# A change to a kernel

A Trainium2 kernel in Tile. Each change is traced through the code before it is run; then its result is given, and at the end why.

## The inputs

From the reference program:

~~~python
D_MODEL = 1024
BATCH = 1
SEQ = 256
DEPTH = 2
D_MIX = D_MODEL
SSD_INNER = D_MODEL // 2
SSD_HEAD_DIM = 64
SSD_HEADS = SSD_INNER // SSD_HEAD_DIM
SSD_GROUPS = 2
SSD_HEADS_PER_GROUP = SSD_HEADS // SSD_GROUPS
SSD_STATE = 64
SSD_CONV = 4
SSD_CHUNK = 128
SSD_CONV_DIM = SSD_INNER + 2 * SSD_GROUPS * SSD_STATE
DT_MIN = 0.001
DT_MAX = 0.1
MLA_HEADS = 4
MLA_Q_RANK = D_MODEL // 4
MLA_KV_RANK = D_MODEL // 8
MLA_NOPE = 64
MLA_ROPE = 32
MLA_V = 64
MLA_OUT = MLA_HEADS * MLA_V
MLA_SCALE = (MLA_NOPE + MLA_ROPE) ** -0.5
MLA_Q_BLOCK = 128
ROPE_THETA = 10000.0
GM_GROUPS = 4
GM_GROUP_DIM = 64
GM_WIDTH = GM_GROUPS * GM_GROUP_DIM
GM_CHUNK = 128
IN_SIZES = (SSD_INNER, SSD_INNER, SSD_GROUPS * SSD_STATE, SSD_GROUPS * SSD_STATE, SSD_HEADS,
            MLA_Q_RANK, MLA_KV_RANK, MLA_ROPE, GM_WIDTH, GM_WIDTH)
D_IN = sum(IN_SIZES)
D_FF = 2816
N_EXPERTS = 8
TOP_K = 2
DN_ALPHA = (2 * DEPTH) ** 0.25
DN_BETA = (8 * DEPTH) ** -0.25
LN_EPS = 1e-5
RMS_EPS = 1e-6
def setup_inputs(seed=0):
    out = dict(first_inputs(seed))
    for name, value in second_inputs(seed + 1).items():
        if name != "x":
            out[name + "_2"] = value
    return out
def setup_inputs(seed=0):
    import zlib
    import numpy as np
    out = dict(_drawn_inputs(seed))
    spreads = {}
    factors = {'ssd_conv_b': 3.813,
     'ssd_d': 4.956,
     'ssd_norm_w': 4.964,
     'mla_q_norm': 8.0,
     'mla_kv_norm': 8.0,
     'gm_ln_g': 8.0,
     'gm_ln_b': 8.0,
     'b_mod_2': 3.017,
     'norm_mix_2': 8.0,
     'moba_q_norm_2': 8.0,
     'moba_k_norm_2': 8.0,
     'moba_out_norm_2': 8.0,
     'diff_q_norm_2': 8.0,
     'diff_k_norm_2': 8.0,
     'diff_lambda_2': 4.617,
     'diff_subln_2': 8.0,
     'norm_ffn_2': 7.094}
    for name, (base, spread) in spreads.items():
        noise = np.random.default_rng([zlib.crc32(name.encode()), seed]).standard_normal(out[name].shape)
        drawn = base * np.exp(spread * noise) if base else spread * noise
        out[name] = __import__('jax').numpy.asarray(drawn.astype(out[name].dtype))
    for name, factor in factors.items():
        out[name] = (out[name] * factor).astype(out[name].dtype)
    return out
~~~

## The kernel

This version passes the check below. Parts that the changes do not touch are left out, as marked.

~~~python
import math
from contextlib import ExitStack, contextmanager
import numpy as np
import concourse.bass as bass
import concourse.tile as tile
from concourse import mybir
from concourse._compat import with_exitstack
F32 = mybir.dt.float32
F32R = mybir.dt.float32r
BF16 = mybir.dt.bfloat16
I32 = mybir.dt.int32
ACT = mybir.ActivationFunctionType
ALU = mybir.AluOpType
AX = mybir.AxisListType
PSUM = bass.MemoryType.PSUM
D = 1024
KD = 8
T = 256
FF = 2816
NE = 8
EPS_LN = 1e-5
EPS = 1e-6
ALPHA = (2 * 2) ** 0.25
MLA_SCALE = 96 ** -0.5
NEG = -1.0e30
C_ID, C_LE, C_LT, C_NEG, C_RT, C_COS, C_SIN, C_INV, C_IOTA, C_TIE, C_END = np.cumsum(
# ... lines 27 to 49 left out
class _Net:
    def __init__(self, ctx, tc, a, out):
        self.tc, self.nc, self.a, self.out = tc, tc.nc, a, out
        self.pools = {}
        self.ctx = ctx
        for name, bufs in (("const", 1), ("raw", 5), ("hi", 5), ("lo", 5), ("x", 3), ("h", 1),
                           ("t", 32), ("macc", 1), ("gate", 2), ("col", 10)):
            self.pools[name] = ctx.enter_context(tc.tile_pool(name=name, bufs=bufs))
        self.pp = ctx.enter_context(tc.tile_pool(name="ps", bufs=4, space=PSUM))
        self.pa = ctx.enter_context(tc.tile_pool(name="pa", bufs=4, space=PSUM))
        self.n = 0
    def tl(self, pool, shape, dt=F32, tag=None, bufs=None):
        self.n += 1
        kw = {} if bufs is None else {"bufs": bufs}
        return self.pools[pool].tile(shape, dt, name=f"{pool}{self.n}", tag=tag or pool, **kw)
    def sc(self, shape, dt=F32):
        b = int(np.prod(shape[1:])) * (2 if dt == BF16 else 4)
        pool = "t" if b <= 128 else "sh" if b <= 512 else "s1" if b <= 1088 else "s2" if b <= 2048 else "s4" if b <= 4096 else "s8"
        return self.tl(pool, shape, dt)
    @contextmanager
    def phase(self, **sizes):
        saved = dict(self.pools)
        with ExitStack() as st:
            for name, bufs in sizes.items():
                self.pools[name] = st.enter_context(self.tc.tile_pool(name=name, bufs=bufs))
            yield
        self.pools = saved
    def ps(self, shape=(128, 512), dt=F32):
        self.n += 1
        return self.pp.tile(list(shape), dt, name=f"ps{self.n}", tag="ps")
    def acc(self):
        self.n += 1
        return self.pa.tile([128, 512], F32, name=f"pa{self.n}", tag="pa")
    def raw(self, src):
        k, n = src.shape[1], src.shape[2]
        t = self.tl("raw", [128, 2048])
        v = t[:, :k * n].rearrange("p (k n) -> p k n", k=k)
        self.nc.sync.dma_start(out=v, in_=src)
        return v
    def split(self, v):
        k, n = v.shape[1], v.shape[2]
        H, L = [], []
        for z in range(0, k, k // 2):
            m = k // 2
            h = self.tl("hi", [128, 1024], F32R)[:, :m * n].rearrange("p (k n) -> p k n", k=m)
            l = self.tl("lo", [128, 1024], F32R)[:, :m * n].rearrange("p (k n) -> p k n", k=m)
            self.nc.scalar.copy(h, v[:, z:z + m])
            self.nc.vector.tensor_tensor(l, v[:, z:z + m], h.bitcast(F32), ALU.subtract)
            H += [h[:, j] for j in range(m)]
            L += [l[:, j] for j in range(m)]
        return H, L
    def wcol(self, w, c0, n=256):
        return self.split(self.raw(w.rearrange("(k p) n -> p k n", p=128)[:, :, c0:c0 + n]))
    def wrow(self, w, r0):
        return self.split(self.raw(w.rearrange("(k p) n -> p k n", p=128)[:, r0:r0 + 2, :]))
    def mm3(self, out, a, b, start, stop):
        mm = self.nc.tensor.matmul
        mm(out, lhsT=a[0], rhs=b[0], start=start, stop=False)
        mm(out, lhsT=a[0], rhs=b[1], start=False, stop=False)
        mm(out, lhsT=a[1], rhs=b[0], start=False, stop=stop)
    def mm(self, out, lhsT, rhs, start=True, stop=True):
        self.nc.tensor.matmul(out, lhsT=lhsT, rhs=rhs, start=start, stop=stop)
    def tr(self, out, in_):
        p = in_.shape[0]
        self.nc.tensor.transpose(out, in_, self.ident[:p, :p])
    def rsqrt(self, v, n):
        V = self.nc.vector
# ... lines 117 to 120 left out
        for _ in range(3):
# ... lines 122 to 127 left out
            y2 = self.sc([128, n])
            V.scalar_tensor_tensor(y2, u, 1.5, y, ALU.subtract, ALU.mult)
            y = y2
        return y
    def evac_split(self, ps, hi, lo, A=None, B=None, f32=None):
        S, V = self.nc.scalar, self.nc.vector
        if A is None:
            S.copy(hi, ps)
            V.tensor_tensor(lo, ps, hi.bitcast(F32), ALU.subtract)
            return
        if B is None:
            for j in range(2):
                S.activation(hi[:, j], ps[:, j], ACT.Copy, scale=A[j])
                V.scalar_tensor_tensor(lo[:, j], ps[:, j], A[j], hi[:, j].bitcast(F32), ALU.mult, ALU.subtract)
            return
        f = f32 if f32 is not None else self.sc([128, 2, ps.shape[2]])
        S.activation(f[:, 0], ps[:, 0], ACT.Identity, bias=B[0], scale=A[0])
        V.tensor_scalar(f[:, 1], ps[:, 1], A[1], B[1], ALU.mult, ALU.add)
        S.copy(hi, f)
        V.tensor_tensor(lo, f, hi.bitcast(F32), ALU.subtract)
    def mod_src(self, key):
        l, s, name = key
        a = self.a
        j = {"shift": 0, "scale": 1, "gate": 2}[name]
        if l < 2:
            return a["ada_w"][l, s], a["ada_b"][l, s], j, 0
        return a["w_mod_2"][l - 2], a["b_mod_2"][l - 2], 3 * s + j, KD
    def mod_start(self, keys):
        self.modq = [k for k in keys if self.wanted is None or k in self.wanted]
        self.modpos = 0
    def fill(self, n):
        nc = self.nc
        V = nc.vector
        for _ in range(n):
            if not self.modq:
                return
            key = self.modq[0]
# ... lines 165 to 202 left out
                    V.scalar_tensor_tensor(c, p[:, 0:KD], 1.0 if name == "scale" else 0.0, bc, ALU.add, ALU.add)
                    self.mods[key] = c
    def mod(self, l, s, name):
        assert (l, s, name) in self.mods, (l, s, name)
        return self.mods[(l, s, name)]
    def setup(self):
        nc, a = self.nc, self.a
        S, V = nc.scalar, nc.vector
        cr = self.tl("const", [16, 128], tag="cr")
        S.dma_start(out=cr[0:8], in_=a["c"].rearrange("b (k p) -> (b k) p", p=128))
        S.dma_start(out=cr[8:16], in_=a["c_2"].rearrange("b (k p) -> (b k) p", p=128))
# ... lines 214 to 231 left out
        def stack(tag, names, eng):
            r = self.sc([128, 128])
            q = 0
            for name in names:
                ap = a[name]
                n = int(np.prod(ap.shape)) // 128
                lead = " ".join("abc"[:len(ap.shape) - 1])
                eng.dma_start(out=r[q:q + n], in_=ap.rearrange(f"{lead} (k p) -> ({lead} k) p", p=128))
                self.off[name] = q
                q += n
            return r, q
        def columns(tag, r, q):
            p = self.ps()
            self.tr(p[:, 0:q], r[:q])
            c = self.tl("const", [128, q], tag=tag)
            V.tensor_copy(c, p[:, 0:q])
            return c
# ... lines 249 to 267 left out
        self.maskb = self.tl("const", [128, 384], BF16, tag="maskb")
# ... lines 269 to 280 left out
    def lam_init(l):
        return 0.8 - 0.6 * math.exp(-0.3 * l)
    def c1(self, name, row):
        q = self.off[name] + row * KD
        return self.col1[:, q:q + KD]
    def rows(self, ap, n):
        t = self.sc([128, n])
        self.nc.gpsimd.dma_start(out=t, in_=ap.partition_broadcast(128))
        return t
    def load_x(self, src):
        x = self.tl("x", [128, 2, D])
        v = src.rearrange("(t p) d -> t p d", p=128)
        for t in range(2):
            self.nc.sync.dma_start(out=x[:, t], in_=v[t])
        return x
    def layer_norm(self, xr):
        V = self.nc.vector
        xn = self.tl("x", [128, 2, D])
# ... lines 299 to 309 left out
    def rms_rows(self, x):
        S, V = self.nc.scalar, self.nc.vector
        xn = self.tl("x", [128, 2, D])
        for t in range(2):
            ss = self.sc([128, 1])
            S.activation(xn[:, t], x[:, t], ACT.Square, accum_out=ss)
            v = self.sc([128, 1])
            V.tensor_scalar(v, ss, 1.0 / D, EPS, ALU.mult, ALU.add)
            r = self.rsqrt(v, 1)
            V.tensor_scalar(xn[:, t], x[:, t], r, None, ALU.mult)
        return xn
    def affine(self, xn, g, b):
        V = self.nc.vector
        x = self.tl("x", [128, 2, D])
        gb = self.tl("raw", [128, 2048])
        for r, row in enumerate((g, b)):
            self.nc.sync.dma_start(out=gb[:, r * D:(r + 1) * D], in_=row.partition_broadcast(128))
        for t in range(2):
            V.tensor_tensor(x[:, t], xn[:, t], gb[:, 0:D], ALU.mult)
            V.tensor_tensor(x[:, t], x[:, t], gb[:, D:], ALU.add)
        return x
    def make_h(self, xn, A, B, keep=False):
        hi = self.tl("h", [128, KD, T], F32R, tag="hh")
        lo = self.tl("h", [128, KD, T], F32R, tag="hl")
        f32 = self.tl("s8", [128, KD, T], tag="xeh", bufs=1) if keep else None
        for q in range(4):
            p = self.ps((128, 2, T))
            for t in range(2):
                for j in range(2):
                    k = 2 * q + j
                    self.tr(p[:, j, t * 128:(t + 1) * 128], xn[:, t, k * 128:(k + 1) * 128])
            s = slice(2 * q, 2 * q + 2)
            self.evac_split(p, hi[:, s], lo[:, s], [A[:, 2 * q + j:2 * q + j + 1] for j in range(2)],
                            [B[:, 2 * q + j:2 * q + j + 1] for j in range(2)], None if f32 is None else f32[:, s])
        return (hi, lo, f32) if keep else (hi, lo)
    def ab(self, l, s, g=None, b=None):
        V = self.nc.vector
        sc, sh = self.mod(l, s, "scale"), self.mod(l, s, "shift")
        if g is None:
            return sc, sh
        A = self.tl("col", [128, KD])
        V.tensor_tensor(A, sc, g, ALU.mult)
        if b is None:
            return A, sh
        B = self.tl("col", [128, KD])
        V.tensor_tensor(B, sc, b, ALU.mult)
        V.tensor_tensor(B, B, sh, ALU.add)
        return A, B
    def resid_ln(self, get, x, gate):
        V = self.nc.vector
        xr = self.tl("x", [128, 2, D])
        for t in range(2):
            for h in range(2):
                s = slice(h * 512, (h + 1) * 512)
                V.tensor_tensor(xr[:, t, s], get(t, h), gate[:, s], ALU.mult)
            V.scalar_tensor_tensor(xr[:, t], x[:, t], ALPHA, xr[:, t], ALU.mult, ALU.add)
        return self.layer_norm(xr)
    def resid(self, get, x, gate):
        V = self.nc.vector
        xr = self.tl("x", [128, 2, D])
        for t in range(2):
            for h in range(2):
                s = slice(h * 512, (h + 1) * 512)
                V.tensor_tensor(xr[:, t, s], get(t, h), gate[:, s], ALU.mult)
            V.tensor_tensor(xr[:, t], x[:, t], xr[:, t], ALU.add)
        return xr
    def proj_nat(self, h, w, c0):
        W = self.wcol(w, c0)
        p = self.ps((128, 2, 256))
        for t in range(2):
            for k in range(KD):
                s = slice(t * 128, (t + 1) * 128)
                self.mm3(p[:, t], (h[0][:, k, s], h[1][:, k, s]), (W[0][k], W[1][k]), k == 0, k == KD - 1)
        return p
    def proj_tr(self, h, W, j, out):
        for k in range(KD):
            s = slice(j * 128, (j + 1) * 128)
            self.mm3(out, (W[0][k][:, s], W[1][k][:, s]), (h[0][:, k], h[1][:, k]), k == 0, k == KD - 1)
    def down(self, accs, blocks):
        mm = self.nc.tensor.matmul
        for t in range(2):
            s = slice(t * 128, (t + 1) * 128)
            for y, W, start, stop in blocks:
                for ia, ib in ((0, 0), (0, 1), (1, 0)):
                    for h in range(2):
                        mm(accs[t][h], lhsT=y[ia][:, s], rhs=W[ib][:, h * 512:(h + 1) * 512],
                           start=start and ia == 0 and ib == 0, stop=stop and ia == 1)
    def ffn(self, h, w1, w3, w2, fill):
        nc = self.nc
        S, V = nc.scalar, nc.vector
        accs = [[self.acc() for _ in range(2)] for _ in range(2)]
        nstep = FF // 256
        pend = []
        def flush():
            g, W, i = pend.pop(0)
            self.down(accs, [((g[0][:, j], g[1][:, j]), (W[0][j], W[1][j]), i == 0 and j == 0, i == nstep - 1 and j == 1)
                             for j in range(2)])
        for i in range(nstep):
            pss = []
            for w in (w1, w3):
                W = self.wcol(w, i * 256)
                p = self.ps((128, 2, T))
                for j in range(2):
                    self.proj_tr(h, W, j, p[:, j])
                pss.append(p)
            W2 = self.wrow(w2, 2 * i)
            sa = self.sc([128, 2, T])
            S.activation(sa, pss[0], ACT.Silu)
            g = self.sc([128, 2, T])
            V.tensor_tensor(g, sa, pss[1], ALU.mult)
            gh, gl = self.sc([128, 2, T], F32R), self.sc([128, 2, T], F32R)
            S.copy(gh, g)
            V.tensor_tensor(gl, g, gh.bitcast(F32), ALU.subtract)
            pend.append(((gh, gl), W2, i))
            if len(pend) > 1:
                flush()
            self.fill(fill)
        flush()
        return lambda t, hh: accs[t][hh]
    def mixer(self, l, h, fill):
        nc, a = self.nc, self.a
        S, V, G = nc.scalar, nc.vector, nc.gpsimd
# ... lines 432 to 437 left out
        src = a["mla_w_qb"][l].rearrange("(k p) (h e) -> p k h e", p=128, h=4)
# ... lines 439 to 442 left out
        G.dma_start(out=wkv, in_=a["mla_w_kvb"][l].rearrange("p (h e) -> p h e", h=4))
        ws = self.sc([128, 4, 128])
        G.dma_start(out=ws, in_=a["gm_w_s"][l].rearrange("g t s -> t g s"))
# ... lines 446 to 457 left out
        for gi in range(3):
            W = self.wcol(w, 512 + 256 * gi)
# ... lines 460 to 496 left out
        ax, e, d, s, s2, pl, mx, dt = (sm() for _ in range(8))
        V.scalar_tensor_tensor(ax, dtx, -1.0, dtx, ALU.mult, ALU.max)
        S.activation(e, ax, ACT.Exp, scale=-1.0)
# ... lines 500 to 541 left out
        st = self.sc([128, 512])
# ... lines 543 to 634 left out
        of = self.sc([128, 2, T])
# ... lines 636 to 640 left out
        for hd in range(4):
# ... lines 642 to 644 left out
            PT = self.probs_T(P)
# ... lines 646 to 709 left out
        for i, (r0, y) in enumerate(parts):
            W = self.wrow(wo, r0)
# ... lines 712 to 714 left out
    def scores(self, qT, kT):
        p = self.acc()
        self.mm(p[:, 0:384], self.identb, self.maskb, True, False)
        self.mm(p[:, 0:128], qT[:, 0:128], kT[:, 0:128], False, False)
        self.mm(p[:, 128:384], qT[:, 128:256], kT[:, 0:256], False, True)
        return p
    def softmax(self, p, scale, scol, sm):
        S, V = self.nc.scalar, self.nc.vector
# ... lines 723 to 725 left out
        nb = self.sc([128, 2])
        if scol is None:
            V.tensor_scalar(nb, m, -scale, None, ALU.mult)
        else:
            V.scalar_tensor_tensor(nb, m, -1.0, scol, ALU.mult, ALU.mult)
        P = self.tl("P", [128, 384])
        for t, s in ((0, slice(0, 128)), (1, slice(128, 384))):
            S.activation(P[:, s], p[:, s], ACT.Exp, bias=nb[:, t:t + 1],
                         scale=scale if scol is None else scol[:, t:t + 1], accum_out=sm[:, t:t + 1])
        return P
    def probs_T(self, P):
        p = self.ps()
        for b in range(3):
            self.tr(p[:, b * 128:(b + 1) * 128], P[:, b * 128:(b + 1) * 128])
        PT = self.tl("P", [128, 384])
        self.nc.scalar.copy(PT, p[:, 0:384])
        return PT
    def moe(self, xn, A, B, hf, fill):
        nc, a = self.nc, self.a
        S, V, G = nc.scalar, nc.vector, nc.gpsimd
        wr = self.sc([128, KD, NE])
        G.dma_start(out=wr, in_=a["moe_router"][0].rearrange("(k p) e -> p k e", p=128))
        p = self.ps()
        for t in range(2):
            for k in range(KD):
                self.mm(p[:, t * 8:t * 8 + 8], hf[:, k, t * 128:(t + 1) * 128], wr[:, k], k == 0, k == KD - 1)
        L = self.sc([128, 2, NE])
        V.tensor_copy(L, p[:, 0:16].rearrange("p (t e) -> p t e", t=2))
        La = L[:, :, :, None].to_broadcast([128, 2, NE, NE])
        Lb = L[:, :, None, :].to_broadcast([128, 2, NE, NE])
        gt, eq = self.sc([128, 2, NE, NE]), self.sc([128, 2, NE, NE])
        V.tensor_tensor(gt, Lb, La, ALU.is_gt)
        V.tensor_tensor(eq, Lb, La, ALU.is_equal)
        tie = self.tie.rearrange("p (e f) -> p e f", e=NE)[:, None].to_broadcast([128, 2, NE, NE])
        V.tensor_tensor(eq, eq, tie, ALU.mult)
        V.tensor_tensor(gt, gt, eq, ALU.add)
        sel = self.sc([128, 2, NE])
        V.reduce_sum(sel, gt, axis=AX.X)
        V.tensor_scalar(sel, sel, 1.5, None, ALU.is_lt)
        m = self.sc([128, 2])
        V.reduce_max(m, L, axis=AX.X)
        gate = self.sc([128, 2, NE])
        V.tensor_tensor(gate, L, m.unsqueeze(2).to_broadcast([128, 2, NE]), ALU.subtract)
        S.activation(gate, gate, ACT.Exp)
        V.tensor_tensor(gate, gate, sel, ALU.mult)
        V.reduce_sum(m, gate, axis=AX.X)
        V.reciprocal(m, m)
        V.tensor_tensor(gate, gate, m.unsqueeze(2).to_broadcast([128, 2, NE]), ALU.mult)
        p = self.ps()
        self.mm(p[:, 0:8], self.tri_lt, sel[:, 0])
        self.mm(p[:, 8:16], self.ones, sel[:, 0], True, False)
        self.mm(p[:, 8:16], self.tri_lt, sel[:, 1], False, True)
        pos = self.sc([128, 2, NE])
        V.scalar_tensor_tensor(pos, p[:, 0:16].rearrange("p (t e) -> p t e", t=2), 1.0, sel, ALU.add, ALU.mult)
        V.tensor_scalar(pos, pos, -1.0, None, ALU.add)
        xh = self.tl("x", [128, 2, D], F32R)
        xl = self.tl("h", [128, 2, D], F32R, tag="hl")
        S.copy(xh, xn)
        V.tensor_tensor(xl, xn, xh.bitcast(F32), ALU.subtract)
        ysum = self.tl("h", [128, 2, D], tag="hh")
        G.memset(ysum, 0.0)
        self.experts(0, pos, gate, xh, xl, A, B, ysum)
        p = self.ps()
        for t in range(2):
            self.mm(p[:, 0:8], self.ones, sel[:, t], t == 0, t == 1)
        cnt = self.sc([128, 1])
        V.reduce_max(cnt, p[:, 0:8], axis=AX.X)
        ci = self.sc([128, 1], I32)
        V.tensor_copy(ci, cnt)
        most = nc.values_load(ci[0:1, 0:1], min_val=0, max_val=T)
        with self.tc.If(most > 128):
            self.experts(128, pos, gate, xh, xl, A, B, ysum)
        return ysum
    def expert_in(self, base, es, pos, gate, xh, xl, A, B):
        S, V = self.nc.scalar, self.nc.vector
        P = self.sc([128, 2, 2, 128], F32R)
        for i, e in enumerate(es):
            for t in range(2):
                V.tensor_scalar(P[:, t, i], self.iota, float(base), pos[:, t, e:e + 1], ALU.add, ALU.is_equal)
        xT = []
        hi = self.tl("s8", [128, KD, 2, 128], F32R, tag="xeh", bufs=1)
        lo = self.tl("s8", [128, KD, 2, 128], F32R, tag="xel", bufs=1)
        for q in range(4):
            p = self.ps((128, 2, 256))
            for j in range(2):
                k = 2 * q + j
                for t in range(2):
                    for i, x in enumerate((xh, xl)):
                        self.mm(p[:, j], x[:, t, k * 128:(k + 1) * 128], P[:, t].rearrange("p i s -> p (i s)"),
                                t == 0 and i == 0, t == 1 and i == 1)
            s = slice(2 * q, 2 * q + 2)
            f3 = lambda ap: ap.rearrange("p k i s -> p k (i s)")
            self.evac_split(p, f3(hi[:, s]), f3(lo[:, s]), [A[:, 2 * q + j:2 * q + j + 1] for j in range(2)],
                            [B[:, 2 * q + j:2 * q + j + 1] for j in range(2)])
        PT, gs = [], []
        for i, e in enumerate(es):
            p = self.ps()
            for t in range(2):
                self.tr(p[:, t * 128:(t + 1) * 128], P[:, t, i].bitcast(F32))
            pt = self.sc([128, T], F32R)
            S.copy(pt, p[:, 0:T])
            PT.append(pt)
            p = self.ps()
            for t in range(2):
                self.mm(p[:, 0:1], P[:, t, i].bitcast(F32), gate[:, t, e:e + 1], t == 0, t == 1)
            g = self.sc([128, 1])
            V.tensor_copy(g, p[:, 0:1])
            gs.append(g)
        return hi, lo, PT, gs
    def experts(self, base, pos, gate, xh, xl, A, B, ysum):
        nc, a = self.nc, self.a
        S, V = nc.scalar, nc.vector
        pre = {}
        w1, w3, w2 = (a[n][0] for n in ("moe_w1", "moe_w3", "moe_w2"))
        blocks = [(f, min(512, FF - f)) for f in range(0, FF, 512)]
        for e in range(NE):
            if e % 2 == 0:
                pre = self.expert_in(base, (e, e + 1), pos, gate, xh, xl, A, B)
            hi, lo, PT, gs = pre
            i = e % 2
            ya = [self.acc() for _ in range(2)]
            pend = []
            def flush():
                g, Ws, f0, n = pend.pop(0)
                for b in range(n // 128):
                    k = f0 // 128 + b
                    W = Ws[b // 2]
                    for ia, ib in ((0, 0), (0, 1), (1, 0)):
                        for h in range(2):
                            nc.tensor.matmul(ya[h], lhsT=g[ia][:, b], rhs=W[ib][b % 2][:, h * 512:(h + 1) * 512],
                                             start=k == 0 and ia == 0 and ib == 0, stop=k == FF // 128 - 1 and ia == 1)
            for f0, n in blocks:
                pss = []
                for w in (w1[e], w3[e]):
                    p = self.ps()
                    wv = w.rearrange("(k p) n -> p k n", p=128)
                    kk = 2048 // n
                    for k0 in range(0, KD, kk):
                        W = self.split(self.raw(wv[:, k0:k0 + kk, f0:f0 + n]))
                        for k in range(k0, k0 + kk):
                            self.mm3(p[:, 0:n], (hi[:, k, i], lo[:, k, i]), (W[0][k - k0], W[1][k - k0]), k == 0, k == KD - 1)
                    pss.append(p)
                W2 = [self.wrow(w2[e], f0 // 128 + 2 * b) for b in range(n // 256)]
                sa = self.sc([128, 512])
                S.activation(sa[:, 0:n], pss[0][:, 0:n], ACT.Silu)
                g = self.sc([128, 512])
                V.tensor_tensor(g[:, 0:n], sa[:, 0:n], pss[1][:, 0:n], ALU.mult)
                p = self.ps((128, 4, 128))
                nb = n // 128
                for b in range(nb):
                    self.tr(p[:, b], g[:, b * 128:(b + 1) * 128])
                gh, gl = self.sc([128, 4, 128], F32R), self.sc([128, 4, 128], F32R)
                S.copy(gh[:, 0:nb], p[:, 0:nb])
                V.tensor_tensor(gl[:, 0:nb], p[:, 0:nb], gh[:, 0:nb].bitcast(F32), ALU.subtract)
                pend.append(((gh, gl), W2, f0, n))
                if len(pend) > 1:
                    flush()
            flush()
            yh, yl = self.sc([128, 2, 512], F32R), self.sc([128, 2, 512], F32R)
            for h in range(2):
                S.activation(yh[:, h], ya[h], ACT.Copy, scale=gs[i])
                V.scalar_tensor_tensor(yl[:, h], ya[h], gs[i], yh[:, h].bitcast(F32), ALU.mult, ALU.subtract)
            for t in range(2):
                for h in range(2):
                    p = self.acc()
                    s = slice(t * 128, (t + 1) * 128)
                    self.mm(p, PT[i][:, s], yh[:, h], True, False)
                    self.mm(p, PT[i][:, s], yl[:, h], False, True)
                    q = slice(h * 512, (h + 1) * 512)
                    V.tensor_tensor(ysum[:, t, q], p, ysum[:, t, q], ALU.add)
    def rope_setup(self):
        nc, a = self.nc, self.a
        S, V, G = nc.scalar, nc.vector, nc.gpsimd
        pi = self.sc([128, 2], I32)
        G.dma_start(out=pi, in_=a["positions_2"].rearrange("b (t p) -> p (b t)", p=128))
        pf = self.sc([128, 2])
        V.tensor_copy(pf, pi)
        inv = self.cst_inv
        sm = lambda: self.sc([128, 2, 8])
        ang = sm()
        for t in range(2):
            V.tensor_scalar(ang[:, t], inv, pf[:, t:t + 1], None, ALU.mult)
        MAGIC = 1.5 * 2.0 ** 23
        two_pi = 2 * math.pi
        def rnd(dst, src, unit):
            V.tensor_scalar(dst, src, 1.0 / unit, MAGIC, ALU.mult, ALU.add)
            V.tensor_scalar(dst, dst, MAGIC, None, ALU.subtract)
        def sub_round(x):
            n = sm()
            V.tensor_scalar(n, x, MAGIC, MAGIC, ALU.add, ALU.subtract)
            V.tensor_tensor(x, x, n, ALU.subtract)
# ... lines 917 to 957 left out
    def attn2(self, l, h, fill):
        nc, a = self.nc, self.a
        S, V, G = nc.scalar, nc.vector, nc.gpsimd
# ... lines 961 to 1033 left out
        def attend(u, qkT, v, scol):
# ... lines 1035 to 1042 left out
            for hd in range(4):
                if moba:
                    PT = self.probs_T(Ps[hd])
                    vs = slice(hd * 64, (hd + 1) * 64)
                else:
# ... lines 1048 to 1056 left out
                    PT = self.probs_T(P0)
# ... lines 1058 to 1078 left out
            for j in range(2):
                for t in range(2):
                    self.tr(p[:, j, t * 128:(t + 1) * 128], on[:, t, j * 128:(j + 1) * 128])
            yh, yl = (self.tl("y", [128, 2, T], F32R) for _ in range(2))
            gcol = cc("moba_out_norm_2" if moba else "diff_subln_2")
            self.evac_split(p, yh, yl, [gcol, gcol])
            return yh, yl
        us = [project(0)]
        ys = []
        for u in range(4):
            if u < 3:
                us.append(project(u + 1))
            ys.append(attend(u, *us[u]))
            self.fill(fill)
        accs = [[self.acc() for _ in range(2)] for _ in range(2)]
        for u, y in enumerate(ys):
            W = self.wrow(wo, 2 * u)
            self.down(accs, [((y[0][:, j], y[1][:, j]), (W[0][j], W[1][j]), u == 0 and j == 0, u == 3 and j == 1)
                             for j in range(2)])
        return lambda t, hh: accs[t][hh]
    def run(self, first=0, last=8, x_in=None):
        a, nc = self.a, self.nc
        FFN = dict(s2=12, mraw=4)
        MIX = dict(sh=5, s1=9, s2=18, P=4, mraw=2)
        MOE = dict(s8=1, sh=4, s1=2, s2=6, s4=2)
        ATT = dict(sh=5, s1=3, s2=13, P=4, y=8, mraw=2)
        SC, SH, GA = "scale", "shift", "gate"
        plan = {
            0: [(0, 0, SC), (0, 0, SH)],
            1: [(0, 0, GA), (0, 1, SC), (0, 1, SH)],
# ... lines 1109 to 1115 left out
        self.wanted = None
        if (first, last) != (0, 8):
            self.wanted = {((s - 1) // 2, (s - 1) % 2, n) for s in range(max(first, 1), last + 1) for n in (SC, SH, GA)}
            pre = [k for s in range(max(first, 1)) for k in plan.get(s, [])]
            plan = dict(plan)
            plan[0] = pre
        self.modq = []
        with self.phase(sh=12, s1=1, s2=3, mraw=8):
            self.early = True
            setup = self.setup()
            next(setup)
            self.mod_start(plan[0])
            x = self.load_x(x_in if x_in is not None else a["x"])
            xn, g, b, x_rows = x, None, None, None
            if first == 0:
                xn = self.layer_norm(x)
            self.fill(1000)
            for _ in setup:
                pass
            if first == 0:
                g, b = self.c1("ln0_g", 0), self.c1("ln0_b", 0)
                x_rows = (a["ln0_g"], a["ln0_b"])
            self.rope_setup()
            self.early = False
        for s in range(max(first, 1), min(last, 4) + 1):
            l, i = (s - 1) // 2, (s - 1) % 2
            with self.phase(**(MIX if i == 0 else FFN if l == 0 else MOE)):
                A, B = self.ab(l, i, g, b)
                h = self.make_h(xn, A, B, keep=s == 4)
                if x_rows is not None:
                    x = self.affine(xn, *x_rows)
                self.mod_start(plan.get(s, []))
                if i == 0:
                    get = self.mixer(l, h, 2)
                elif l == 0:
                    get = self.ffn(h, a["ffn_w1"][0], a["ffn_w3"][0], a["ffn_w2"][0], 5)
                else:
                    ysum = self.moe(xn, A, B, h[2], ())
                    get = lambda t, hh: ysum[:, t, hh * 512:(hh + 1) * 512]
                xn = self.resid_ln(get, x, self.mod(l, i, "gate"))
                g, b = self.c1("post_ln_g", s - 1), self.c1("post_ln_b", s - 1)
                x_rows = (a["post_ln_g"][l, i], a["post_ln_b"][l, i])
        if first < 5:
            x = self.affine(xn, *x_rows)
        for s in range(max(first, 5), last + 1):
            l, i = (s - 5) // 2, (s - 5) % 2
            with self.phase(**(FFN if i else ATT)):
                A, B = self.ab(2 + l, i, self.c1("norm_ffn_2" if i else "norm_mix_2", l))
                xn = self.rms_rows(x)
                h = self.make_h(xn, A, B)
                self.mod_start(plan.get(s, []))
                if i == 0:
                    get = self.attn2(l, h, 8)
                else:
                    get = self.ffn(h, a["w_gate_2"][l], a["w_up_2"][l], a["w_down_2"][l], 3)
                x = self.resid(get, x, self.mod(2 + l, i, "gate"))
        v = self.out.rearrange("(t p) d -> t p d", p=128)
        for t in range(2):
            nc.sync.dma_start(out=v[t], in_=x[:, t])
@with_exitstack
def kernel_body(ctx: ExitStack, tc: tile.TileContext, a: dict, out: bass.AP):
    _Net(ctx, tc, a, out).run()
_INS = [
# ... lines 1179 to 1185 left out
def kernel(**inputs):
# ... lines 1187 to 1191 left out
    aps = {
        name[3:-5]: nc.dram_tensor(name, v.shape, mybir.dt.from_np(v.dtype), kind="ExternalInput").ap()
# ... lines 1194 to 1196 left out
    out = nc.dram_tensor("out_0_dram", (1, T, D), F32, kind="ExternalOutput").ap()
# ... lines 1198 to 1202 left out
~~~

## The check

Each version is built for the chip and then run in the instruction-level simulator with its race detector on. The run must end, and the outputs must be finite and agree with the reference within bounds. A version can fail by a data race, a semaphore race, a deadlock, NaN or inf, wrong values, a read of memory that it has not written, or a refusal by the build. The simulator fills memory that was never written with NaN and refuses most reads of bytes that still belong to an earlier tile. Tile gives a tile its slot at its first write; tiles of one tag take their slots in the order in which the code first writes them, while other ready work may be reordered; a deadlock over slots is found when the kernel is built. The race detector takes semaphore waits and drains, with what follows from them, as order. Queue order serves between TensorE's matmuls and transposes, except in the row-tile case below; on another engine it does not order a compute instruction's write after an earlier compute instruction's read, whatever the distance. It also counts as data races, when nothing orders them, two engines on one PSUM bank and 32-partition quadrant, reads included; two matmuls from different row tiles of one tiling mode into one bank and quadrant; and two Pool instructions in which different Q7 cores both read or both write the same 16 partitions, the cores being counted from each operand's start partition. A wait on an engine's compute instruction covers its earlier compute instructions. Most reads of SBUF or PSUM bytes last written under another tensor's name are refused, padding included.

## Change 1, to the kernel above

~~~diff
--- before.py
+++ after.py
@@ -55,8 +55,6 @@
         for name, bufs in (("const", 1), ("raw", 5), ("hi", 5), ("lo", 5), ("x", 3), ("h", 1),
                            ("t", 32), ("macc", 1), ("gate", 2), ("col", 10)):
             self.pools[name] = ctx.enter_context(tc.tile_pool(name=name, bufs=bufs))
-        self.pp = ctx.enter_context(tc.tile_pool(name="ps", bufs=4, space=PSUM))
-        self.pa = ctx.enter_context(tc.tile_pool(name="pa", bufs=4, space=PSUM))
         self.n = 0
     def tl(self, pool, shape, dt=F32, tag=None, bufs=None):
         self.n += 1
@@ -71,15 +69,19 @@
         saved = dict(self.pools)
         with ExitStack() as st:
             for name, bufs in sizes.items():
-                self.pools[name] = st.enter_context(self.tc.tile_pool(name=name, bufs=bufs))
+                kw = {"space": PSUM} if name in ("pp", "pa", "ya") else {}
+                self.pools[name] = st.enter_context(self.tc.tile_pool(name=name, bufs=bufs, **kw))
             yield
         self.pools = saved
     def ps(self, shape=(128, 512), dt=F32):
         self.n += 1
-        return self.pp.tile(list(shape), dt, name=f"ps{self.n}", tag="ps")
+        return self.pools["pp"].tile(list(shape), dt, name=f"ps{self.n}", tag="pp")
     def acc(self):
         self.n += 1
-        return self.pa.tile([128, 512], F32, name=f"pa{self.n}", tag="pa")
+        return self.pools["pa"].tile([128, 512], F32, name=f"pa{self.n}", tag="pa")
+    def ya(self):
+        self.n += 1
+        return self.pools["ya"].tile([128, 512], F32, name=f"ya{self.n}", tag="ya")
     def raw(self, src):
         k, n = src.shape[1], src.shape[2]
         t = self.tl("raw", [128, 2048])
@@ -129,7 +131,7 @@
             V.scalar_tensor_tensor(y2, u, 1.5, y, ALU.subtract, ALU.mult)
             y = y2
         return y
-    def evac_split(self, ps, hi, lo, A=None, B=None, f32=None):
+    def evac_split(self, ps, hi, lo, A=None, B=None):
         S, V = self.nc.scalar, self.nc.vector
         if A is None:
             S.copy(hi, ps)
@@ -140,7 +142,7 @@
                 S.activation(hi[:, j], ps[:, j], ACT.Copy, scale=A[j])
                 V.scalar_tensor_tensor(lo[:, j], ps[:, j], A[j], hi[:, j].bitcast(F32), ALU.mult, ALU.subtract)
             return
-        f = f32 if f32 is not None else self.sc([128, 2, ps.shape[2]])
+        f = self.sc([128, 2, ps.shape[2]])
         S.activation(f[:, 0], ps[:, 0], ACT.Identity, bias=B[0], scale=A[0])
         V.tensor_scalar(f[:, 1], ps[:, 1], A[1], B[1], ALU.mult, ALU.add)
         S.copy(hi, f)
@@ -328,10 +330,22 @@
             V.tensor_tensor(x[:, t], xn[:, t], gb[:, 0:D], ALU.mult)
             V.tensor_tensor(x[:, t], x[:, t], gb[:, D:], ALU.add)
         return x
-    def make_h(self, xn, A, B, keep=False):
+    def make_hf(self, xn, A, B):
+        S, V = self.nc.scalar, self.nc.vector
+        f = self.tl("h", [128, KD, T], tag="hh")
+        for q in range(4):
+            p = self.ps((128, 2, T))
+            for t in range(2):
+                for j in range(2):
+                    k = 2 * q + j
+                    self.tr(p[:, j, t * 128:(t + 1) * 128], xn[:, t, k * 128:(k + 1) * 128])
+            k = 2 * q
+            S.activation(f[:, k], p[:, 0], ACT.Identity, bias=B[:, k:k + 1], scale=A[:, k:k + 1])
+            V.tensor_scalar(f[:, k + 1], p[:, 1], A[:, k + 1:k + 2], B[:, k + 1:k + 2], ALU.mult, ALU.add)
+        return f
+    def make_h(self, xn, A, B):
         hi = self.tl("h", [128, KD, T], F32R, tag="hh")
         lo = self.tl("h", [128, KD, T], F32R, tag="hl")
-        f32 = self.tl("s8", [128, KD, T], tag="xeh", bufs=1) if keep else None
         for q in range(4):
             p = self.ps((128, 2, T))
             for t in range(2):
@@ -340,8 +354,8 @@
                     self.tr(p[:, j, t * 128:(t + 1) * 128], xn[:, t, k * 128:(k + 1) * 128])
             s = slice(2 * q, 2 * q + 2)
             self.evac_split(p, hi[:, s], lo[:, s], [A[:, 2 * q + j:2 * q + j + 1] for j in range(2)],
-                            [B[:, 2 * q + j:2 * q + j + 1] for j in range(2)], None if f32 is None else f32[:, s])
-        return (hi, lo, f32) if keep else (hi, lo)
+                            [B[:, 2 * q + j:2 * q + j + 1] for j in range(2)])
+        return hi, lo
     def ab(self, l, s, g=None, b=None):
         V = self.nc.vector
         sc, sh = self.mod(l, s, "scale"), self.mod(l, s, "shift")
@@ -740,7 +754,7 @@
         PT = self.tl("P", [128, 384])
         self.nc.scalar.copy(PT, p[:, 0:384])
         return PT
-    def moe(self, xn, A, B, hf, fill):
+    def route(self, xn, hf):
         nc, a = self.nc, self.a
         S, V, G = nc.scalar, nc.vector, nc.gpsimd
         wr = self.sc([128, KD, NE])
@@ -782,9 +796,11 @@
         xl = self.tl("h", [128, 2, D], F32R, tag="hl")
         S.copy(xh, xn)
         V.tensor_tensor(xl, xn, xh.bitcast(F32), ALU.subtract)
-        ysum = self.tl("h", [128, 2, D], tag="hh")
-        G.memset(ysum, 0.0)
-        self.experts(0, pos, gate, xh, xl, A, B, ysum)
+        ysum = [[self.acc() for _ in range(2)] for _ in range(2)]
+        for t in range(2):
+            for h in range(2):
+                for q in range(2):
+                    self.mm(ysum[t][h][:, q * 256:(q + 1) * 256], self.maskb[:, 128:256], self.maskb[:, 128:384], True, False)
         p = self.ps()
         for t in range(2):
             self.mm(p[:, 0:8], self.ones, sel[:, t], t == 0, t == 1)
@@ -792,19 +808,44 @@
         V.reduce_max(cnt, p[:, 0:8], axis=AX.X)
         ci = self.sc([128, 1], I32)
         V.tensor_copy(ci, cnt)
-        most = nc.values_load(ci[0:1, 0:1], min_val=0, max_val=T)
+        return pos, gate, xh, xl, ysum, ci
+    def moe_over(self, st, A, B, MOE):
+        pos, gate, xh, xl, ysum, ci = st
+        most = self.nc.values_load(ci[0:1, 0:1], min_val=0, max_val=T)
         with self.tc.If(most > 128):
-            self.experts(128, pos, gate, xh, xl, A, B, ysum)
-        return ysum
+            with self.phase(**MOE):
+                self.experts(128, pos, gate, xh, xl, A, B, ysum, self.granules(), False)
+    def granules(self):
+        a = self.a
+        w1, w3, w2 = (a[n][0] for n in ("moe_w1", "moe_w3", "moe_w2"))
+        order = []
+        for e in range(NE):
+            prev = None
+            for f0 in [*range(0, FF, 512), FF]:
+                n = min(512, FF - f0)
+                if n:
+                    kk = 2048 // n
+                    for w in (w1[e], w3[e]):
+                        wv = w.rearrange("(k p) n -> p k n", p=128)
+                        order += [wv[:, k0:k0 + kk, f0:f0 + n] for k0 in range(0, KD, kk)]
+                if prev is not None:
+                    wv = w2[e].rearrange("(k p) n -> p k n", p=128)
+                    order += [wv[:, k:k + 2] for k in range(prev // 128, f0 // 128, 2)]
+                prev = f0
+        return order
     def expert_in(self, base, es, pos, gate, xh, xl, A, B):
         S, V = self.nc.scalar, self.nc.vector
         P = self.sc([128, 2, 2, 128], F32R)
         for i, e in enumerate(es):
             for t in range(2):
                 V.tensor_scalar(P[:, t, i], self.iota, float(base), pos[:, t, e:e + 1], ALU.add, ALU.is_equal)
-        xT = []
-        hi = self.tl("s8", [128, KD, 2, 128], F32R, tag="xeh", bufs=1)
-        lo = self.tl("s8", [128, KD, 2, 128], F32R, tag="xel", bufs=1)
+        if es[0] % 4 == 0:
+            hi, lo = (self.tl("xe", [128, KD, 2, 128], F32R, tag=t) for t in ("xeh", "xel"))
+        else:
+            hi, lo = self.tl("h", [128, KD, 2, 128], F32R, tag="hh"), self.tl("x", [128, KD, 2, 128], F32R)
+        PT, gs = [], []
+        yield hi, lo, PT, gs
+        f3 = lambda ap: ap.rearrange("p k i s -> p k (i s)")
         for q in range(4):
             p = self.ps((128, 2, 256))
             for j in range(2):
@@ -814,62 +855,75 @@
                         self.mm(p[:, j], x[:, t, k * 128:(k + 1) * 128], P[:, t].rearrange("p i s -> p (i s)"),
                                 t == 0 and i == 0, t == 1 and i == 1)
             s = slice(2 * q, 2 * q + 2)
-            f3 = lambda ap: ap.rearrange("p k i s -> p k (i s)")
-            self.evac_split(p, f3(hi[:, s]), f3(lo[:, s]), [A[:, 2 * q + j:2 * q + j + 1] for j in range(2)],
-                            [B[:, 2 * q + j:2 * q + j + 1] for j in range(2)])
-        PT, gs = [], []
+            f = self.sc([128, 2, 256])
+            for j in range(2):
+                c = slice(2 * q + j, 2 * q + j + 1)
+                S.activation(f[:, j], p[:, j], ACT.Identity, bias=B[:, c], scale=A[:, c])
+            S.copy(f3(hi[:, s]), f)
+            V.tensor_tensor(f3(lo[:, s]), f, f3(hi[:, s]).bitcast(F32), ALU.subtract)
+            yield
         for i, e in enumerate(es):
             p = self.ps()
             for t in range(2):
                 self.tr(p[:, t * 128:(t + 1) * 128], P[:, t, i].bitcast(F32))
+                self.mm(p[:, 256:257], P[:, t, i].bitcast(F32), gate[:, t, e:e + 1], t == 0, t == 1)
             pt = self.sc([128, T], F32R)
             S.copy(pt, p[:, 0:T])
             PT.append(pt)
-            p = self.ps()
-            for t in range(2):
-                self.mm(p[:, 0:1], P[:, t, i].bitcast(F32), gate[:, t, e:e + 1], t == 0, t == 1)
             g = self.sc([128, 1])
-            V.tensor_copy(g, p[:, 0:1])
+            V.tensor_copy(g, p[:, 256:257])
             gs.append(g)
-        return hi, lo, PT, gs
-    def experts(self, base, pos, gate, xh, xl, A, B, ysum):
-        nc, a = self.nc, self.a
+            yield
+    def experts(self, base, pos, gate, xh, xl, A, B, ysum, order, last, ready=()):
+        nc = self.nc
         S, V = nc.scalar, nc.vector
-        pre = {}
-        w1, w3, w2 = (a[n][0] for n in ("moe_w1", "moe_w3", "moe_w2"))
+        mm = nc.tensor.matmul
+        order = list(order)
+        ready = list(ready)
+        def weights():
+            src = order.pop(0)
+            if ready:
+                return ready.pop(0)()
+            return self.split(self.raw(src))
         blocks = [(f, min(512, FF - f)) for f in range(0, FF, 512)]
+        new = lambda e: self.expert_in(base, (e, e + 1), pos, gate, xh, xl, A, B)
+        nxt = new(0)
         for e in range(NE):
-            if e % 2 == 0:
-                pre = self.expert_in(base, (e, e + 1), pos, gate, xh, xl, A, B)
-            hi, lo, PT, gs = pre
             i = e % 2
-            ya = [self.acc() for _ in range(2)]
-            pend = []
-            def flush():
-                g, Ws, f0, n = pend.pop(0)
-                for b in range(n // 128):
-                    k = f0 // 128 + b
-                    W = Ws[b // 2]
+            if i == 0:
+                got = next(nxt) if e == 0 else got
+                for _ in nxt:
+                    pass
+                hi, lo, PT, gs = got
+                nxt = new(e + 2) if e + 2 < NE else iter(())
+                got = None
+            ya = [self.ya() for _ in range(2)]
+            def down(prev, b0):
+                g, f0 = prev
+                W = weights()
+                for b in range(2):
+                    k = f0 // 128 + b0 + b
                     for ia, ib in ((0, 0), (0, 1), (1, 0)):
                         for h in range(2):
-                            nc.tensor.matmul(ya[h], lhsT=g[ia][:, b], rhs=W[ib][b % 2][:, h * 512:(h + 1) * 512],
-                                             start=k == 0 and ia == 0 and ib == 0, stop=k == FF // 128 - 1 and ia == 1)
+                            mm(ya[h], lhsT=g[ia][:, b0 + b], rhs=W[ib][b][:, h * 512:(h + 1) * 512],
+                               start=k == 0 and ia == 0 and ib == 0, stop=k == FF // 128 - 1 and ia == 1)
+            prev = None
             for f0, n in blocks:
                 pss = []
-                for w in (w1[e], w3[e]):
+                for w in range(2):
                     p = self.ps()
-                    wv = w.rearrange("(k p) n -> p k n", p=128)
                     kk = 2048 // n
                     for k0 in range(0, KD, kk):
-                        W = self.split(self.raw(wv[:, k0:k0 + kk, f0:f0 + n]))
+                        W = weights()
                         for k in range(k0, k0 + kk):
                             self.mm3(p[:, 0:n], (hi[:, k, i], lo[:, k, i]), (W[0][k - k0], W[1][k - k0]), k == 0, k == KD - 1)
                     pss.append(p)
-                W2 = [self.wrow(w2[e], f0 // 128 + 2 * b) for b in range(n // 256)]
                 sa = self.sc([128, 512])
                 S.activation(sa[:, 0:n], pss[0][:, 0:n], ACT.Silu)
                 g = self.sc([128, 512])
                 V.tensor_tensor(g[:, 0:n], sa[:, 0:n], pss[1][:, 0:n], ALU.mult)
+                if prev is not None:
+                    down(prev, 0)
                 p = self.ps((128, 4, 128))
                 nb = n // 128
                 for b in range(nb):
@@ -877,22 +931,22 @@
                 gh, gl = self.sc([128, 4, 128], F32R), self.sc([128, 4, 128], F32R)
                 S.copy(gh[:, 0:nb], p[:, 0:nb])
                 V.tensor_tensor(gl[:, 0:nb], p[:, 0:nb], gh[:, 0:nb].bitcast(F32), ALU.subtract)
-                pend.append(((gh, gl), W2, f0, n))
-                if len(pend) > 1:
-                    flush()
-            flush()
+                if prev is not None:
+                    down(prev, 2)
+                    if f0 != 512:
+                        got = got or next(nxt, None)
+                        next(nxt, None)
+                prev = (gh, gl), f0
+            down(prev, 0)
             yh, yl = self.sc([128, 2, 512], F32R), self.sc([128, 2, 512], F32R)
             for h in range(2):
                 S.activation(yh[:, h], ya[h], ACT.Copy, scale=gs[i])
                 V.scalar_tensor_tensor(yl[:, h], ya[h], gs[i], yh[:, h].bitcast(F32), ALU.mult, ALU.subtract)
             for t in range(2):
                 for h in range(2):
-                    p = self.acc()
                     s = slice(t * 128, (t + 1) * 128)
-                    self.mm(p, PT[i][:, s], yh[:, h], True, False)
-                    self.mm(p, PT[i][:, s], yl[:, h], False, True)
-                    q = slice(h * 512, (h + 1) * 512)
-                    V.tensor_tensor(ysum[:, t, q], p, ysum[:, t, q], ALU.add)
+                    self.mm(ysum[t][h], PT[i][:, s], yh[:, h], False, False)
+                    self.mm(ysum[t][h], PT[i][:, s], yl[:, h], False, last and e == NE - 1)
     def rope_setup(self):
         nc, a = self.nc, self.a
         S, V, G = nc.scalar, nc.vector, nc.gpsimd
@@ -1098,10 +1152,11 @@
         return lambda t, hh: accs[t][hh]
     def run(self, first=0, last=8, x_in=None):
         a, nc = self.a, self.nc
-        FFN = dict(s2=12, mraw=4)
-        MIX = dict(sh=5, s1=9, s2=18, P=4, mraw=2)
-        MOE = dict(s8=1, sh=4, s1=2, s2=6, s4=2)
-        ATT = dict(sh=5, s1=3, s2=13, P=4, y=8, mraw=2)
+        FFN = dict(s2=12, mraw=4, pp=4, pa=4)
+        MIX = dict(sh=5, s1=9, s2=18, P=4, mraw=2, pp=4, pa=4)
+        ROUTE = dict(sh=4, s1=2, s2=4)
+        MOE = dict(xe=1, s1=4, s2=10, s4=2)
+        ATT = dict(sh=5, s1=3, s2=13, P=4, y=8, mraw=2, pp=4, pa=4)
         SC, SH, GA = "scale", "shift", "gate"
         plan = {
             0: [(0, 0, SC), (0, 0, SH)],
@@ -1120,7 +1175,7 @@
             plan = dict(plan)
             plan[0] = pre
         self.modq = []
-        with self.phase(sh=12, s1=1, s2=3, mraw=8):
+        with self.phase(sh=12, s1=1, s2=3, mraw=8, pp=4, pa=4):
             self.early = True
             setup = self.setup()
             next(setup)
@@ -1139,19 +1194,28 @@
             self.early = False
         for s in range(max(first, 1), min(last, 4) + 1):
             l, i = (s - 1) // 2, (s - 1) % 2
-            with self.phase(**(MIX if i == 0 else FFN if l == 0 else MOE)):
+            with self.phase(**(MIX if i == 0 else FFN if l == 0 else dict(pp=2, ya=2, pa=4))):
                 A, B = self.ab(l, i, g, b)
-                h = self.make_h(xn, A, B, keep=s == 4)
-                if x_rows is not None:
-                    x = self.affine(xn, *x_rows)
-                self.mod_start(plan.get(s, []))
-                if i == 0:
-                    get = self.mixer(l, h, 2)
-                elif l == 0:
-                    get = self.ffn(h, a["ffn_w1"][0], a["ffn_w3"][0], a["ffn_w2"][0], 5)
+                if s == 4:
+                    with self.phase(**ROUTE):
+                        hf = self.make_hf(xn, A, B)
+                        x = self.affine(xn, *x_rows) if x_rows is not None else x
+                        st = self.route(xn, hf)
+                    if True:
+                        self.moe_over(st, A, B, MOE)
+                    with self.phase(**MOE):
+                        ysum = st[4]
+                        self.experts(0, *st[:4], A, B, ysum, self.granules(), True)
+                    get = lambda t, hh: ysum[t][hh]
                 else:
-                    ysum = self.moe(xn, A, B, h[2], ())
-                    get = lambda t, hh: ysum[:, t, hh * 512:(hh + 1) * 512]
+                    h = self.make_h(xn, A, B)
+                    if x_rows is not None:
+                        x = self.affine(xn, *x_rows)
+                    self.mod_start(plan.get(s, []))
+                    if i == 0:
+                        get = self.mixer(l, h, 2)
+                    else:
+                        get = self.ffn(h, a["ffn_w1"][0], a["ffn_w3"][0], a["ffn_w2"][0], 5)
                 xn = self.resid_ln(get, x, self.mod(l, i, "gate"))
                 g, b = self.c1("post_ln_g", s - 1), self.c1("post_ln_b", s - 1)
                 x_rows = (a["post_ln_g"][l, i], a["post_ln_b"][l, i])
~~~

### Trace

1. The hunks, in order.
   - `__init__`, `phase`, `ps`, `acc`, `ya`: the PSUM pools move into phases. Tags are `pp`, `pa` and `ya`, one bank per tile.
   - `evac_split`, `make_h`: the `f32` output goes.
   - `make_hf`: a new fp32 h in tag `hh`.
   - `route`: `ysum` becomes four `pa` banks, zeroed by bf16 matmuls from `maskb`.
   - `moe_over`: the overflow branch under `If`, now before the base pass.
   - `granules`: the list of weight slices.
   - `expert_in`: a generator with buffers alternating between `xe` and `hh`/`x`. The gate column shares the transposes' bank at column 256.
   - `experts`: weights are popped in order, `down` comes in halves, and `ysum` accumulates in PSUM.
   - `run`: new phase sizes, with `pp=2, ya=2, pa=4` for s=4.

2. PSUM banks. Setup, FFN, MIX and ATT use 4+4 = 8. At s=4 it is 2+2+4 = 8, and the inner phases ROUTE and MOE open only SBUF pools. The Trainium skill's PSUM page gives 8 banks, so the count fits. `resid_ln` reads `ysum` inside the outer phase, so its banks are still owned.

3. SBUF at s=4. The old MOE was two 8 KiB tiles, 2 KiB of `sh`, about 2 KiB of `s1`, 12 KiB of `s2` and 8 KiB of `s4`. The new one is 16 + 4 + 20 + 8, 48 KiB. ATT already holds 16 (`y`) + 26 + 6 + `sh` + `s1`, above that, so space closes. `experts` asks for sizes 4 (`t`), 1024 (`s1`), 2048 (`s2`) and 4096 (`s4`); all exist in MOE, and `sh` is needed only in ROUTE (`wr`, `gt`, `eq`: three of four slots).

4. Zeroing `ysum`. The operands are `maskb[:, 128:256]` as weights and `maskb[:, 128:384]` as moving. `scores` uses columns 128:256 for the second token block against the first key block, a causal mask's all-allowed part, hence zeros; the writing lines are left out. Zero times the finite NEG is zero. Two matmuls with start True hit one bank: q=0 sets bits on columns 0:256, then q=1 clears the whole bank's bits and sets 256:512. Does that harm later sums? The first later matmul without start overwrites 0:256 (which held zero) and adds to zero on 256:512. Both give the same answer, so the lost bits do no damage.

5. Order of overflow and base. In the `If`, `last` is False and everything accumulates with start False. The base pass then adds with stop on e=7. If the branch is skipped, step 4's state remains. Sum order does not matter beyond rounding.

6. Weight order. For e=0: f0=0 gives w1 k 0:4, 4:8, then w3 twice. f0=512 gives four, then w2 k=0,2 for prev=0. The code pops four, then `down(prev, 0)` and `down(prev, 2)`. The last block f0=2560, n=256, kk=8 gives one w1 and one w3, then w2 k=16,18. The FF entry adds k=20, popped by the final `down(prev, 0)`. The lists agree; `ready` is empty throughout.

7. Slots. Can `pp=2` block? `pss` takes both; the transpose tile of `g` is third and waits for Silu and the product, both earlier in code. Closed. `x` has three slots: `xn`, `x`, `xh`. `lo` at es=2 needs one, and `xn`'s last readers are the copies in `route`, so its slot comes free. Tag `hh` held `hf`, read only by the router. `s1` has four slots: two `PT` current, two next. `s2` has ten: at most old `gh`, `gl`, new `sa`, `g`, `gh`, `gl`, one `P` and an `f` or two. `ya` of the next expert waits for `yh`/`yl` of this one, issued earlier.

8. Generator trips. Per expert, steps run at f0 = 1024, 1536, 2048, 2560: four, so eight per pair. The first call obtains `got`; six yields follow (four q, two i). The remainder is drained at the next even e, so `PT` and `gs` are full before use. At e=0 `next(nxt)` then draining does the same.

9. The gate column in `expert_in`. The lines are `self.tr(p[:, t * 128:(t + 1) * 128], P[:, t, i].bitcast(F32))` followed in the same loop by `self.mm(p[:, 256:257], P[:, t, i].bitcast(F32), gate[:, t, e:e + 1], t == 0, t == 1)`. Does the open group on column 256 survive the next transpose? Issue order on TensorE is:
   - t=0: transpose to 0:128; matmul with start on column 256, setting its bit.
   - t=1: transpose to 128:256. The transpose is a matmul that starts its own group, over 128 output partitions, in the same 2 KiB bank.
   - t=1: matmul on column 256 without start.

   The Trainium skill's PSUM page says that a start clears the bits of the whole bank on the written quadrants, whichever columns it writes, and that a group interrupted this way overwrites its partial sum without an error. So the t=1 transpose clears column 256's bit on all four quadrants, and the last matmul overwrites. The earlier code had a separate `p` for the gate, so its group was not interrupted.

10. The effect. `g` copies column 256: it holds sums over tokens 128–255 only. For an expert's slot filled by a token in 0–127, the t=1 product is 0, so its gate becomes 0. `S.activation(yh[:, h], ya[h], ACT.Copy, scale=gs[i])` then zeroes that row. Every token in the first half loses its expert output, in every expert. The values are finite; `PT` itself is intact, since clearing bits leaves data.

11. Remaining engine checks. `make_hf` and the new `f` in `expert_in` read PSUM from ScalarE and VectorE, both legal. The reader of `p` and the matmuls that write its bank are ordered by Tile's bank tracking.

12. Weighing. Slots, banks and weight order close. The broken accumulation of step 9 is met on every schedule, because these transposes and matmuls into one bank of one tile keep the order of the code on TensorE; its assumption is that the fp32 transpose carries the start flag, as a packed transpose does. The forecast is finite wrong outputs.

Verdict before the run: it gives wrong values (chance of passing: 7 in 100).

### Result

The version deadlocked.

~~~text
DeadlockException: Deadlock detected!
Tile mraw4922_21176 (needed by I-21177, InstDMACopy from kernel.py::177) is waiting for a slot of tag 'mraw' of pool 'mraw' (bufs=2); all of that tag's slots are held by mraw4920_21170, mraw4921_21173.
Tile macc4919_21169 (needed by I-21172, InstTensorScalarPtr from kernel.py::180) is waiting for a slot of tag 'macc' of pool 'macc' (bufs=1); all of that tag's slots are held by macc4825_20772.
Tile x1242_6109 (needed by I-5610, BassTileConditionalBlock from kernel.py::815) is waiting for a slot of tag 'x' of pool 'x' (bufs=3); only 2 of that tag's slots are held (by x1099_5516, x1111_5570), but this control-flow block can't start until as many are free as its body uses.
If the tiles on a line above must be live at the same time, raise bufs= for their tag or give some of them another tag.
  line 1262, in kernel: with tile.TileContext(nc) as tc:
~~~

## Trying a fix

The third line names the If block. Pool `x` has three slots. Held are `x1099_5516` (`affine`'s result, read by `resid_ln`) and, counting on, `x1111_5570` (`xh`, read again by the base pass). Neither can go before the block. Counting further, `x1242` is `lo` for experts 2 and 3. The changed `expert_in` makes another for 6 and 7: the body makes two `x` tiles, one slot is free. Step 7 counted one live `lo`, but a block needs its slots at the start. The `mraw` and `macc` lines likely follow from later work stuck behind it.

Allocate that `lo` once per `experts` pass. Raising `bufs` would cost 8 KiB throughout. Separately, step 9's `self.mm` into column 256 needs to follow both transposes.

~~~diff
--- before.py
+++ after.py
@@ -834,5 +834,5 @@
                 prev = f0
         return order
-    def expert_in(self, base, es, pos, gate, xh, xl, A, B):
+    def expert_in(self, base, es, pos, gate, xh, xl, A, B, xo):
         S, V = self.nc.scalar, self.nc.vector
         P = self.sc([128, 2, 2, 128], F32R)
@@ -843,5 +843,5 @@
             hi, lo = (self.tl("xe", [128, KD, 2, 128], F32R, tag=t) for t in ("xeh", "xel"))
         else:
-            hi, lo = self.tl("h", [128, KD, 2, 128], F32R, tag="hh"), self.tl("x", [128, KD, 2, 128], F32R)
+            hi, lo = self.tl("h", [128, KD, 2, 128], F32R, tag="hh"), xo
         PT, gs = [], []
         yield hi, lo, PT, gs
@@ -867,4 +867,5 @@
             for t in range(2):
                 self.tr(p[:, t * 128:(t + 1) * 128], P[:, t, i].bitcast(F32))
+            for t in range(2):
                 self.mm(p[:, 256:257], P[:, t, i].bitcast(F32), gate[:, t, e:e + 1], t == 0, t == 1)
             pt = self.sc([128, T], F32R)
@@ -887,5 +888,6 @@
             return self.split(self.raw(src))
         blocks = [(f, min(512, FF - f)) for f in range(0, FF, 512)]
-        new = lambda e: self.expert_in(base, (e, e + 1), pos, gate, xh, xl, A, B)
+        xo = self.tl("x", [128, KD, 2, 128], F32R)
+        new = lambda e: self.expert_in(base, (e, e + 1), pos, gate, xh, xl, A, B, xo)
         nxt = new(0)
         for e in range(NE):
~~~

The body now makes one `x` tile and one slot is free, so the block can start. Experts 6 and 7 rewrite `xo` only after the matmuls of expert 3, which Tile orders; no space is added. With both transposes ahead of the gate group, nothing clears its bits between its two matmuls. What remains is a further slot shortage of the block that this message did not list, or the zeroing of `ysum`, which rests on left-out mask lines. Passing is likelier than not. Chance of passing: 72 in 100.

The patched version stopped with an error in the simulator.

~~~text
RuntimeError: I-5579: start=True matmul into pa1113_5574 clears the has_written bits of its PSUM bank on partitions 0-127 while an accumulation group is still open there (no stop=True yet): that group's next start=False matmul would overwrite its partial sums instead of accumulating
~~~

### A second try, on top of the first

The deadlock is gone; the run now reaches a second fault that it hid. `pa1113` is, counting on from `xh` at 1111 and `xl` at 1112, the first `ysum` bank. The changed `route` zeroes each bank by two matmuls, both with `start` True and `stop` False. The first opens a group on columns 0:256; I-5579 fits the second, whose start on 256:512 clears the bits of the whole bank while that group is open. Step 4 saw the cleared bits and took them as harmless, but the open group is refused. Only the first matmul may start: by the Trainium skill's PSUM page the second, on disjoint columns, finds clear bits and overwrites. So `start` becomes `q == 0`. The other printed groups close before their bank's next start.

~~~diff
--- before.py
+++ after.py
@@ -801,5 +801,5 @@
             for h in range(2):
                 for q in range(2):
-                    self.mm(ysum[t][h][:, q * 256:(q + 1) * 256], self.maskb[:, 128:256], self.maskb[:, 128:384], True, False)
+                    self.mm(ysum[t][h][:, q * 256:(q + 1) * 256], self.maskb[:, 128:256], self.maskb[:, 128:384], q == 0, False)
         p = self.ps()
         for t in range(2):
~~~

One start per `ysum` bank clears its bits, the two halves set all 512 columns to zero, and every later matmul adds until the base pass stops the group at expert 7. No tile or space is added. The remaining risks are that columns 128:256 of `maskb`, written in left-out lines, are not zero, or that a later fault of the expert pass shows. The change follows a documented idiom, so passing is likely. Chance of passing: 80 in 100.

The patched version passed the check.

The run bears out the `x` cure and one start per `ysum` bank together; nothing was run on a chip. The patch cures the deadlock and gives up nothing shown. By step 4's reasoning the sums are the same with one start per `ysum` bank or two, so the last edit to `start` only quiets the check. No run tested the gate's move alone: "needs to follow both transposes" is too strong, before both serves too. "Only the first matmul may start" holds until a stop: `proj_nat` starts one bank twice.

## Why change 1 failed

The deciding rule is the message's own: a control-flow block starts only when as many slots are free as its body uses. Before the change `hi` and `lo` were `s8` tiles, so the `If` body took no new `x` slot.

The second fault's rule is the checker's: no start that clears a bank's bits on partitions where a group is still open. Before, `ysum` was an SBUF tile cleared by `G.memset`, with no group to interrupt.

On a chip. The build stops while the instructions are being ordered, so no program exists and nothing reaches a chip.

The trace in hindsight. Step 7 went wrong in counting one tile at a time, as for straight-line code. Step 5 visited the `If` only for its sums, and no step counted the slots its body uses. The printed code showed both `x` tiles that the body makes and the two that live across it; that the block must have its slots free at once is stated by the message. Step 12's "Slots, banks and weight order close" repeats the error for the slots, so its forecast of finite wrong outputs was false as well: the build stopped before any value was computed.

Step 4 asked whether the lost bits change the sums, and not whether the first group was still open at the second start. The second run refused exactly that. The same lines stand in change 1, so even a finished build would have met this refusal.

Step 8's eight per pair are visits to that branch; where another pair follows, the first visit calls the generator twice, so nine calls meet seven yields, which does no harm.

Step 9's fault, the transpose clearing column 256's bit, is likely but was not run alone. The patched version does not have it: both gate matmuls come after the transposes, and a start clears bits, not the transposed data.

To carry over. To carry over, when a change puts tile allocations inside a control-flow block such as a Tile `If`, count the tiles of each tag that the body uses, those made before it included, up to that tag's `bufs` (the hundreds of `raw` tiles in this body share five slots), and compare with the slots left after the tiles that live across the block and that the body does not use, such as `affine`'s result here. When it opens a PSUM group without a stop, look for any start in that bank on the same 32-partition quadrants before the group's stop, even one that leaves the sums right.
